# A change to a kernel

A Trainium2 kernel in raw Bass. Each change is traced through the code before it is run; then its result is given, and at the end why.

## The inputs

From the reference program:

~~~python
D_MODEL = 1024
BATCH = 1
SEQ = 512
DEPTH = 2
DEC_BATCH = 8
DEC_SEQ = 8
PAST_LEN = 4096
PAGE_SIZE = 128
CONV_WIDTH = 512
CONV_K = 3
RET_HEADS = 4
RET_DK = 128
RET_DV = 256
RET_QK_WIDTH = RET_HEADS * RET_DK
RET_V_WIDTH = RET_HEADS * RET_DV
RET_CHUNK = 128
MEM_LEN = 256
MEM_HEADS = 4
MEM_HEAD_DIM = 128
MEM_WIDTH = MEM_HEADS * MEM_HEAD_DIM
N_BRANCH = 3
D_FF = 4 * D_MODEL
ROPE_BASE = 10000.0
LN_EPS = 1e-5
GN_EPS = 1e-6
DEEPNORM_ALPHA = (2 * DEPTH) ** 0.25
DEEPNORM_BETA = (8 * DEPTH) ** -0.25
SPLITS = (CONV_WIDTH, CONV_WIDTH, CONV_WIDTH, RET_QK_WIDTH, RET_QK_WIDTH,
          RET_V_WIDTH, RET_V_WIDTH, MEM_WIDTH, N_BRANCH * D_MODEL)
IN_WIDTH = sum(SPLITS)
kernel_name = "hybrid_conv_retention_memory_deepnorm_step"
_drawn_inputs = setup_inputs
def setup_inputs(seed: int = 0) -> dict:
    key = jax.random.key(seed)
    ks = jax.random.split(key, 24)
    f32 = jnp.float32
    nrm = lambda k, shape, scale: jax.random.normal(k, shape, f32) * scale
    return {
        "x_prompt": nrm(ks[0], (BATCH, SEQ, D_MODEL), 1.0),
        "x_sample": nrm(ks[1], (DEC_BATCH, DEC_SEQ, D_MODEL), 1.0),
        "cache_mem_k": nrm(ks[2], (DEPTH, DEC_BATCH, MEM_LEN, MEM_HEADS, MEM_HEAD_DIM), 1.0),
        "cache_mem_v": nrm(ks[3], (DEPTH, DEC_BATCH, MEM_LEN, MEM_HEADS, MEM_HEAD_DIM), 1.0),
        "state_conv": nrm(ks[4], (DEPTH, DEC_BATCH, CONV_K - 1, CONV_WIDTH), 1.0),
        "state_ret": nrm(ks[5], (DEPTH, DEC_BATCH, RET_HEADS, RET_DK, RET_DV), RET_DK ** -0.5),
        "mem_prompt": nrm(ks[6], (BATCH, MEM_LEN, D_MODEL), 1.0),
        "w_in": nrm(ks[7], (DEPTH, D_MODEL, IN_WIDTH), D_MODEL ** -0.5),
        "b_gate": nrm(ks[8], (DEPTH, N_BRANCH * D_MODEL), 0.02),
        "conv_w": nrm(ks[9], (DEPTH, CONV_K, CONV_WIDTH), CONV_K ** -0.5),
        "ret_gn_g": 1.0 + nrm(ks[10], (DEPTH, RET_V_WIDTH), 0.02),
        "w_conv_out": nrm(ks[11], (DEPTH, CONV_WIDTH, D_MODEL), CONV_WIDTH ** -0.5),
        "w_ret_out": nrm(ks[12], (DEPTH, RET_V_WIDTH, D_MODEL), RET_V_WIDTH ** -0.5),
        "w_mem_out": nrm(ks[13], (DEPTH, MEM_WIDTH, D_MODEL), MEM_WIDTH ** -0.5),
        "w_out": nrm(ks[14], (DEPTH, D_MODEL, D_MODEL), DEEPNORM_BETA * D_MODEL ** -0.5),
        "w_mem_kv": nrm(ks[15], (DEPTH, D_MODEL, 2 * MEM_WIDTH), D_MODEL ** -0.5),
        "ln1_g": 1.0 + nrm(ks[16], (DEPTH, D_MODEL), 0.02),
        "ln1_b": nrm(ks[17], (DEPTH, D_MODEL), 0.02),
        "w_up": nrm(ks[18], (DEPTH, D_MODEL, D_FF), D_MODEL ** -0.5),
        "w_down": nrm(ks[19], (DEPTH, D_FF, D_MODEL), DEEPNORM_BETA * D_FF ** -0.5),
        "ln2_g": 1.0 + nrm(ks[20], (DEPTH, D_MODEL), 0.02),
        "ln2_b": nrm(ks[21], (DEPTH, D_MODEL), 0.02),
    }
def setup_inputs(seed=0):
    import zlib
    import numpy as np
    out = dict(_drawn_inputs(seed))
    spreads = {}
    factors = {'b_gate': 8.0, 'ret_gn_g': 8.0}
    for name, (base, spread) in spreads.items():
        noise = np.random.default_rng([zlib.crc32(name.encode()), seed]).standard_normal(out[name].shape)
        drawn = base * np.exp(spread * noise) if base else spread * noise
        out[name] = __import__('jax').numpy.asarray(drawn.astype(out[name].dtype))
    for name, factor in factors.items():
        out[name] = (out[name] * factor).astype(out[name].dtype)
    return out
~~~

## The kernel

This version passes the check below. Parts that the changes do not touch are left out, as marked.

~~~python
import numpy as np
import concourse.bass as bass
from concourse import mybir
F32 = mybir.dt.float32
F32R = mybir.dt.float32r
ALU = mybir.AluOpType
ACT = mybir.ActivationFunctionType
AX = mybir.AxisListType
DEPTH = 2
D = 1024
SEQ, NB, TS = 512, 8, 8
NS = NB * TS
N = NS + SEQ
HALF = N // 2
P = 128
KT = D // P
# ... lines 17 to 28 left out
T_RQK, T_RV, T_RG, T_RO, T_KV, T_MQ, T_CC, T_CH, T_CB = 0, 8, 16, 24, 40, 48, 52, 56, 60
T_AM, T_WO, T_FF, TILES = 64, 96, 104, 168
STATE_RING = 6
SEVEN = ((0, 0), (1, 0), (None, 1), (None, 2), (1, 1), (None, 3), (None, 4))
GRP = NB // 2
GT = GRP * TS
# ... lines 35 to 37 left out
RING = 4
PIECE = KT * P
# ... lines 40 to 74 left out
def layers(nc, xT, memT, kT_cache, v_cache, conv_state, ret_state, w_in, w_conv_out, w_ret_out,
# ... lines 76 to 78 left out
    def place(name, shape, dt, offset=None):
        size = 4 * int(np.prod(shape[1:]))
        if offset is None:
            offset, at[0] = at[0], at[0] + (size + 31) // 32 * 32
        return nc.alloc_sbuf_tensor_at(name, shape, dt, offset=offset)
    def here():
        return at[0]
    stage = place("stage", [P, 2, KT, 2 * P], F32)
    w_hi = place("w_hi", [P, RING, PIECE], F32R)
# ... lines 88 to 91 left out
    b_hi = place("b_hi", [P, KT, N], F32R)
# ... lines 93 to 105 left out
    S = place("S", [P, H, DV], F32, a_r + 8192)
    on = place("on", [P, H, DV], F32, a_r + 12288)
    prod = place("prod", [P, 512], F32, a_r + 16384)
    a_g = here()
# ... lines 110 to 130 left out
    mq = c_at("mq", [P, H, N], F32, 0)
    cc = c_at("cc", [P, H, N], F32, 2304)
# ... lines 133 to 143 left out
    relu = c_at("relu", [P, 2, N], F32, 0)
    relu4 = c_at("relu4", [P, 4, HALF], F32, 0)
    y = c_at("y", [P, KT, N], F32, 2 * N)
    s_hi = c_at("s_hi", [P, 4, 4, HALF], F32R, 2 * N)
    s_lo = c_at("s_lo", [P, 4, 4, HALF], F32R, 2 * N + 16 * HALF)
    x_sums = c_at("x_sum", [P, 2, N], F32, 2 * N + 32 * HALF)
    q_hi = place("q_hi", [P, 4, 4, HALF], F32R, a_bhi)
    q_lo = place("q_lo", [P, 4, 4, HALF], F32R, a_blo)
    s_raw = place("s_raw", [P, 4, HALF], F32, a_g)
    part = place("part", [P, 4, HALF], F32, a_g + 4 * 4 * HALF)
    relu_odd = place("relu_odd", [P, 2, N], F32, a_g + 4 * 8 * HALF)
# ... lines 155 to 160 stand in the diff
    tmp = place("tmp", [P, 2, N], F32)
    hist = place("hist", [P, H, NB, 2], F32)
    tail = place("tail", [P, H, 2 * (NB + 1)], F32)
# ... lines 164 to 188 left out
    gp = nc.alloc_psum_tensor("gp", [P, 4, 512], F32)
    qb = nc.alloc_psum_tensor("qb", [P, 4, 512], F32)
    def pair(par):
        return gp[:, 2 * par:2 * par + 2, 0:HALF]
    COLS = (slice(0, HALF), slice(HALF, N))
    def halves(ap):
        return ap.rearrange("p (a b) -> p a b", a=2)
    sem = nc.alloc_semaphore
    split_done = sem("split_done")
    tile_done = sem("tile_done")
    pair_free = [sem(f"pair_free{i}") for i in range(2)]
    stage_full = [sem(f"stage_full{i}") for i in range(2)]
    hi_done = sem("hi_done")
# ... lines 202 to 231 left out
    mq_ready = sem("mq_ready")
    cc_in = sem("cc_in")
# ... lines 234 to 237 left out
    b_ready = sem("b_ready")
# ... lines 239 to 243 left out
    d_ready, sq_ready, sq_added = sem("d_ready"), sem("sq_ready"), sem("sq_added")
    half_sq = [sem(f"half_sq{h}") for h in range(2)]
    half_sq_added = [sem(f"half_sq_added{h}") for h in range(2)]
    half_sum = [sem(f"half_sum{h}") for h in range(2)]
# ... lines 248 to 253 left out
    s_made, s_high, s_split = sem("s_made"), sem("s_high"), sem("s_split")
    b12_in, t_made, t_high, t_split = sem("b12_in"), sem("t_made"), sem("t_high"), sem("t_split")
    raw_high, raw_split = sem("raw_high"), sem("raw_split")
    prod_done, part_in, quarter_made = sem("prod_done"), sem("part_in"), sem("quarter_made")
    act_made, act_high = sem("act_made"), sem("act_high")
# ... lines 259 to 261 left out
        eng.wait_ge(side_full[bank], use(l, bank, tag))
    def drained(eng, l, bank, tag):
        eng.wait_ge(side_free[bank], use(l, bank, tag) + 1)
# ... lines 265 to 279 stand in the diff
        return stage[:, p % 2, 4 * k_half:4 * k_half + 4, column * P:(column + 1) * P]
    def pair_landed(eng, l, g, p):
        t = first_tile(g) + 2 * p
        eng.wait_ge(stage_full[p % 2], l * (TILES * 4) + (t - t % 4) * 4 + 16)
    def seven_free(eng, l, g, p, n):
        if p == 0:
            tile_is_done(eng, l, first_tile(g) - 4 + n // 2)
        else:
            eng.wait_ge(prod_done, 7 * pair_no(l, g, p - 1) + n + 1)
    def t_sum(i):
        return qb[:, i, :].rearrange("p (k c) -> p k c", k=4)
    def relu_of(p):
        return (relu, relu_odd)[p % 2]
# ... lines 293 to 295 left out
    def _(sp):
        def load(l, t, half, src):
            sp.wait_ge(split_done, l * TILES + t + 2)
            rows = src.shape[0] * src.shape[1] // P
            sp.dma_start(stage[:, half, 0:rows, :], src.rearrange("l (k p) c -> p (l k) c", p=P)).then_inc(stage_full[half], 16)
# ... lines 301 to 340 left out
        for h in range(2):
            for k in range(KT):
                sp.wait_ge(y_ready[h], k + 1)
                sp.dma_start(yT[k * P:(k + 1) * P, COLS[h]], y[:, k, COLS[h]]).then_inc(y_out, 16)
# ... lines 345 to 351 left out
    def _(pool):
        pool.sem_inc(split_done, RING)
        def split_four(l, first, rows=(KT, KT), high_made=False, behind=None):
            n = l * TILES + first
            for s in range(RING):
                if behind is None:
                    pool.wait_ge(tile_done, n + s + 1)
                else:
                    pool.wait_ge(prod_done, 7 * behind[1] + min(2 * s + 2, 7))
                    if s == 1 and behind[0]:
                        for i in (1, 0):
                            hidden_low(l, behind[0], 2, i)
                if s % 2 == 0 and not high_made:
                    pool.wait_ge(stage_full[s // 2], l * (TILES * 4) + first * 4 + 16)
                pool.sem_inc(split_begun, 1)
                nk = rows[s // 2]
                raw = stage[:, s // 2, 0:nk, (s % 2) * P:(s % 2 + 1) * P]
                hi, lo = (w[:, s, 0:nk * P].rearrange("p (k c) -> p k c", k=nk) for w in (w_hi, w_lo))
                if not high_made:
                    nc.gpsimd.tensor_scalar(hi, raw, 1.0, 1.0, ALU.mult, ALU.mult).then_inc(hi_done, 1)
                pool.wait_ge(hi_done, n + s + 1)
                for k in range(0, nk, 2):
                    ins = nc.gpsimd.tensor_tensor(lo[:, k:k + 2, :], raw[:, k:k + 2, :],
                                                  hi[:, k:k + 2, :].bitcast(F32), ALU.subtract)
                ins.then_inc(split_done, 1)
        def raw_low(l, g, p, i):
            n = (0, 1, 4)[i]
            q = pair_no(l, g, p)
            raw = quarter(p, *SEVEN[n])
            hi, lo = seven_slot(w_hi, n), seven_slot(w_lo, n)
            pool.wait_ge(raw_high, 3 * q + i + 1)
# ... lines 383 to 385 left out
            ins.then_inc(raw_split, 1)
        def hidden_low(l, g, p, i):
            pool.wait_ge(act_high, 2 * hidden_no(l, g, p) + 2 - i)
# ... lines 389 to 395 stand in the diff
                raw_low(l, g, p, 1)
                if g and p >= 2:
                    hidden_low(l, g, p - 2, 0)
                raw_low(l, g, p, 2)
                pool.wait_ge(raw_split, 3 * pair_no(l, g, p) + 3)
                pool.wait_ge(t_made, 4 * pair_no(l, g, p) + 4)
                pool.sem_inc(hi_done, 2)
                pool.sem_inc(split_done, 2)
        def layer(l, last):
            with pool.Fori(0, T_KV // RING - 1) as it:
# ... lines 406 to 424 stand in the diff
                hi, lo = (w[:, q // 4 * 2:q // 4 * 2 + 2, k * P:(k + 1) * P] for w in (w_hi, w_lo))
                ins = nc.gpsimd.tensor_tensor(lo, stage[:, q // 4, k, :].rearrange("p (s c) -> p s c", s=2),
                                              hi.bitcast(F32), ALU.subtract)
            ins.then_inc(first_split, 1)
            if q % 4 == 3:
                pool.wait_ge(first_split, q + 1)
                pool.sem_inc(stage_full[q // 4], 16)
                pool.sem_inc(hi_done, 2)
                pool.sem_inc(split_done, 2)
# ... lines 434 to 440 left out
    def _(pe):
        mm = nc.tensor.matmul
        pe.sem_inc(tile_done, RING)
        def product(l, t, half_t, i, hi, lo, nk=KT, wait_k=None, within=None):
            pe.wait_ge(split_done, l * TILES + t + 1 + RING)
            pe.wait_ge(pair_free[i % 2], l * (TILES // 2) + half_t + 1)
            n, last = 0, None
            for k in range(nk):
                if wait_k is not None:
                    wait_k(k)
                for w, x in ((w_hi, hi), (w_hi, lo), (w_lo, hi)):
                    for half in range(2):
                        last = mm(gp[:, 2 * (i % 2) + half, 0:HALF], w[:, i % 4, k * P:(k + 1) * P],
                                  x(k, half), start=(n == 0), stop=(n == 3 * nk - 1))
                    n += 1
                if within is not None and k == nk // 2 - 1:
                    within()
            last.then_inc(tile_done, 1)
        def half_product(l, t, part):
            i = t % 2
            if part == 0:
                pe.wait_ge(split_done, l * TILES + t + 1 + RING)
                pe.wait_ge(pair_free[i], l * (TILES // 2) + t // 2 + 1)
# ... lines 464 to 480 left out
        def four_a(l, t, ks_between):
# ... lines 482 to 502 left out
            for j in (2, 3):
                may_start_a(l, t, j)
                half_rows(j, 0, *X, range(KT)).then_inc(half_done, 1)
        def four_b(l, t, bank_free):
# ... lines 507 to 514 left out
            for j in (2, 3):
                pe.wait_ge(bank_free, l * 4 + j + 1)
                half_rows(j, 1, *X, range(KT)).then_inc(tile_done, 1)
# ... lines 518 to 536 left out
        X = (tiles_of(x_hi), tiles_of(x_lo))
# ... lines 538 to 543 left out
        def average(bank, rows, start=True, stop=True):
            last = f32(qb[:, bank, 0:HALF], per_d, rows, start=start, stop=stop)
            if stop:
                last.then_inc(side_full[bank], 1)
        def norm_shift(l, x):
            pe.wait_ge(shift_sum, l * 2 + x + 1)
            for h in range(2):
                take(l, h, ("shift", x))
# ... lines 552 to 570 stand in the diff
            return f32(out, in_, ident[0:p, 0:p])
        for l in range(DEPTH):
            four_a(l, T_RQK, ks_between=lambda: norm_stats(l - 1, 1, 1) if l else None)
            four_b(l, T_RQK, rot_a)
            for i in range(4, 8):
                product(l, T_RQK + i, (T_RQK + i) // 2, i, *X)
            pe.wait_ge(short_in, l + 1)
            with pe.Fori(0, 2) as j:
                for i in (0, 2):
                    pe.wait_ge(split_done, l * TILES + j * 4 + T_RV + i + 2 + RING)
                    for t in (1, 2, 3, 4, 0):
                        first = 0 if t == 0 else NS + (t - 1) * P
                        if t == 1:
                            pe.wait_ge(pair_free[0], l * (TILES // 2) + j * 2 + (T_RV + i) // 2 + 1)
                        elif t == 0:
                            pe.wait_ge(pair_free[1], l * (TILES // 2) + j * 2 + (T_RV + i) // 2 + 1)
# ... lines 587 to 606 left out
            def scores(c):
                cols = slice(NS + c * P, NS + (c + 1) * P)
# ... lines 609 to 750 left out
            for i in range(4):
                t = T_KV + i
                pe.wait_ge(split_done, l * TILES + t + 1 + RING)
                pe.wait_ge(pair_free[i % 2], l * (TILES // 2) + t // 2 + 1)
# ... lines 755 to 761 left out
            for i in (0, 2):
                t = T_KV + 4 + i
                pe.wait_ge(split_done, l * TILES + t + 2 + RING)
                pe.wait_ge(pair_free[i // 2], l * (TILES // 2) + (T_KV + 4) // 2 + 1)
# ... lines 766 to 773 left out
            def seven_products(g, p):
# ... lines 775 to 780 left out
                def one(n, bank, rows, start):
                    hi, lo = rows
                    for k in range(4):
                        for m, (w, x) in enumerate(((w_hi, hi), (w_hi, lo), (w_lo, hi))):
                            last = mm(gp[:, bank, 0:HALF], seven_slot(w, n)[:, k, :], x[k], start=(start and k == m == 0),
                                      stop=(k == 3 and m == 2), **({} if start else {"skip_group_check": True}))
                    last.then_inc(prod_done, 1)
                pe.wait_ge(raw_split, 3 * q + 1)
                pe.wait_ge(pair_free[0], l * (TILES // 2) + half_t + 1)
                one(0, a, rows_of(0, 0), True)
# ... lines 791 to 797 stand in the diff
                pe.wait_ge(t_split, 4 * q + 2)
                pe.wait_ge(part_in, 4 * q + 1)
                one(3, a, rows_sum(1), False)
                pe.wait_ge(raw_split, 3 * q + 3)
                pe.wait_ge(part_in, 4 * q + 2)
                one(4, c, rows_sum(3), False)
                pe.wait_ge(t_split, 4 * q + 3)
                pe.wait_ge(part_in, 4 * q + 3)
                one(5, a, rows_sum(2), False)
                pe.wait_ge(t_split, 4 * q + 4)
# ... lines 808 to 814 stand in the diff
                    product(l, j * 4 + T_MQ + i, j * 2 + (T_MQ + i) // 2, i, *X)
            Z = (tiles_of(b_hi, 0), tiles_of(b_lo, 0))
            Y = (tiles_of(b_hi, 4), tiles_of(b_lo, 4))
            def gate_of(n, within=None):
                t = T_AM + 4 * (n // 2) + n % 2
                product(l, t, t // 2, n % 2, *X, within=within)
            def out_of(n):
                t = T_AM + 4 * (n // 2) + 2 + n % 2
                product(l, t, t // 2, 2 + n % 2, *(Y if n >= KT else Z), nk=4)
            pe.wait_ge(mq_ready, l * 4 + 4)
# ... lines 825 to 957 left out
    def _(act):
        act_fn = nc.scalar.activation
        for p in range(KT // 2):
            rows = slice(2 * p * P, (2 * p + 2) * P)
            act.dma_start(r[:, 2 * p:2 * p + 2, COLS[0]],
                          xT[rows, COLS[0]].rearrange("(k p) c -> p k c", p=P)).then_inc(x_in[0][p], 16)
        for q in range(KT):
            act.wait_ge(first_in[q], 16)
            hi = w_hi[:, q // 4 * 2:q // 4 * 2 + 2, q % 4 * 2 * P:(q % 4 + 1) * 2 * P]
            act_fn(hi.rearrange("p s (k c) -> p k s c", k=2),
                   stage[:, q // 4, q % 4 * 2:q % 4 * 2 + 2, :].rearrange("p k (s c) -> p k s c", s=2),
                   ACT.Copy).then_inc(first_hi, 1)
        def free_pair(ins, i):
            ins.then_inc(pair_free[i % 2], 1)
        def gate_tile(l, t, i, br, tile):
            tile_is_done(act, l, t)
# ... lines 974 to 979 stand in the diff
                return act_fn(dst[64:P, 1], src(slice(0, 64)), ACT.Copy)
            def rot_first_half(l, j):
                act.wait_ge(half_done, l * 16 + j + 1)
                act.wait_ge(rot_done, l * 8 + 2)
                turn(l, j, lambda p: gp[p, j, 0:HALF], rot4[:, j]).then_inc(rot_a, 1)
# ... lines 985 to 989 left out
            act_fn(x_short[:, :, NS:2 * NS], x_lo[:, :, 0:NS].bitcast(F32), ACT.Copy).then_inc(short_in, 1)
# ... lines 991 to 993 left out
            for j in range(4):
                tile_is_done(act, l, T_RQK + j)
                act.wait_ge(rot_a_done, l * 4 + j + 1)
                turn(l, j, lambda p: gp[p, j, 0:HALF], rot4[:, j]).then_inc(rot_in, 1)
                act.wait_ge(rot_in, l * 8 + j + 1)
                act.sem_inc(pair_free[j // 2], 1)
            for i in range(4, 8):
# ... lines 1001 to 1006 left out
                act.sem_inc(pair_free[i % 2], 1)
# ... lines 1008 to 1013 left out
            for i in range(4):
                cols = slice(i * 2 * P, (i + 1) * 2 * P)
                act.wait_ge(values_done, l * 4 + i + 1)
                act_fn(v[:, 1:5, cols], gp[:, 0:2, :].rearrange("p a (b c) -> p (a b) c", b=2), ACT.Copy).then_inc(v_ready, 1)
                act.wait_ge(v_ready, l * 4 + i + 1)
                act.sem_inc(pair_free[0], 1)
                tile_is_done(act, l, T_RV + 2 * i + 1)
                act_fn(v_low[:, cols], gp[NS:P, 2, 0:2 * P], ACT.Copy).then_inc(v_low_in, 1)
            def sigmoid(i):
                tile_is_done(act, l, T_RG + i)
                if i >= 2:
                    act.wait_ge(pair_free[i % 2], l * (TILES // 2) + (T_RG + i - 2) // 2 + 2)
# ... lines 1026 to 1081 left out
            act.dma_start(mt_raw[:, :, :], memT.rearrange("(k p) m -> p k m", p=P)).then_inc(mem_in, 16)
            for i in range(STATE_RING):
                act.wait_ge(s_out_done[i], (l + 1) * 16 * state_loads(i))
            for i in range(4):
# ... lines 1086 to 1154 stand in the diff
                tile_is_done(act, l, T_KV + i)
                act_fn(km[:, i, :], gp[:, 2 * (i % 2), 0:ML], ACT.Copy).then_inc(km_ready, 1)
# ... lines 1157 to 1175 stand in the diff
                          tail[:, :, :].rearrange("p a b -> p (a b)")).then_inc(tail_out, 16)
            def cache_in(i):
                src = (kT_cache[bass.ds(l, 1), i, :, :].rearrange("l p c -> (l p) c") if i < NB else
# ... lines 1179 to 1190 left out
            def conv_gate(n):
                t = T_AM + 4 * (n // 2) + n % 2
                if n >= 4:
                    act.wait_ge(pair_free[n % 2], l * (TILES // 2) + (t - 8 + 2) // 2 + 2)
# ... lines 1195 to 1205 left out
            def transposed(h):
                b0 = 2 * (h % 2)
                for m in range(2):
# ... lines 1209 to 1211 left out
                    act_fn(pT[:, m, :], qb[:, b0 + m, :], ACT.Copy).then_inc(side_free[b0 + m], 1)
# ... lines 1213 to 1241 left out
            act_fn(ov[:, :], qb[:, 1, 0:2 * P], ACT.Copy).then_inc(side_free[1], 1)
# ... lines 1243 to 1246 left out
            for m in range(KT):
                if m == 0:
                    act.wait_ge(m_ready, l * 8 + 8)
                act_fn(r[:, m, :], x_hi[:, m, :].bitcast(F32), ACT.Copy, scale=ALPHA).then_inc(scaled_in, 1)
            def norm(x, start_next):
# ... lines 1252 to 1256 left out
                act_fn(halves(shift[:, :]), qb[:, 0:2, 0:HALF], ACT.Copy, scale=KT / SHIFT_TILES).then_inc(shift_in, 1)
                act.wait_ge(shift_in, n + 1)
                for bank in (0, 1):
                    act.sem_inc(side_free[bank], 1)
                for k in range(4):
                    act.wait_ge(d_ready, n * 4 + k + 1)
                    if k >= 2:
                        act.wait_ge(sq_added, n * 3 + 1)
                    act_fn(sq[:, k % 2, :], r[:, k, :], ACT.Square).then_inc(sq_ready, 1)
                def square(h, k):
                    if h == 0:
                        act.wait_ge(added_a, n * 4 + k - 4 + 1)
                    else:
                        act.wait_ge(pair_free[(k - 4) // 2],
# ... lines 1271 to 1279 stand in the diff
                def root_of(h):
                    act.wait_ge(lvar_in, n * 2 + h + 1)
                    act_fn(var[:, COLS[h]], var[:, COLS[h]], ACT.Sqrt).then_inc(lstd_in, 1)
                def high(h, k):
                    act.wait_ge(y1_ready[h], n * 8 + k + 1)
                    if last:
                        act_fn(y[:, k, COLS[h]], r[:, k, COLS[h]], ACT.Identity, bias=vcol(b + k)).then_inc(y_ready[h], 1)
                    else:
                        act_fn(x_hi[:, k, COLS[h]], r[:, k, COLS[h]], ACT.Identity, bias=vcol(b + k)).then_inc(xh_in[h], 1)
                for k in range(4, 7):
                    square(0, k)
                act_fn(warm[:, :], per_d[:, 0:1], ACT.Sqrt)
# ... lines 1292 to 1305 stand in the diff
                if last:
                    act_fn(racc[:, COLS[1]], qb[:, 1, 0:HALF], ACT.Copy).then_inc(last_mean_in, 1)
                root_of(1)
# ... lines 1309 to 1321 left out
            def relu_first_half(j):
                act.wait_ge(half_done, l * 16 + 8 + j + 1)
                act.wait_ge(hid_ready, l * 32 + 2)
                act_fn(relu4[:, j, :], gp[:, j, 0:HALF], ACT.Relu).then_inc(relu_a, 1)
            act_fn(lb1_scaled[:, :], vec[:, V_LB1:V_LB1 + KT], ACT.Copy, scale=ALPHA).then_inc(lb1_in, 1)
# ... lines 1327 to 1333 left out
            def relu_tile(g, i):
                tile_is_done(act, l, g * 16 + T_FF + i)
                act.wait_ge(hid_ready, l * 32 + i + 1)
                act_fn(halves(relu[:, i % 2, :]), pair(i % 2), ACT.Relu).then_inc(relu_in, 1)
                act.wait_ge(relu_in, l * 8 + i + 1)
                act.sem_inc(pair_free[i % 2], 1)
            for j in range(4):
                tile_is_done(act, l, T_FF + j)
                act.wait_ge(hidden_a, l * 4 + j + 1)
                act_fn(relu4[:, j, :], gp[:, j, 0:HALF], ACT.Relu).then_inc(relu_in, 1)
                act.wait_ge(relu_in, l * 8 + j + 1)
                act.sem_inc(pair_free[j // 2], 1)
# ... lines 1346 to 1364 left out
    def _(dve):
# ... lines 1366 to 1388 left out
        for l in range(DEPTH):
# ... lines 1390 to 1406 left out
            for i in range(4):
                cols = slice(i * 2 * P, (i + 1) * 2 * P)
# ... lines 1409 to 1434 left out
            def decays(c):
                cols = slice(NS + c * P, NS + (c + 1) * P)
# ... lines 1437 to 1458 left out
            def masked_queries():
                link(vec_.memset(q_of[:, :, :, :], 0.0))
                for b in range(NB):
                    cols, own = slice(b * TS, (b + 1) * TS), slice(b % GRP * TS, (b % GRP + 1) * TS)
# ... lines 1463 to 1539 left out
            for g in range(2):
                cols = slice(g * GT, (g + 1) * GT)
# ... lines 1542 to 1556 left out
            def row_sums(g, k):
# ... lines 1558 to 1566 left out
                vec_.tensor_tensor(s_raw[:, 3, :], a12, s_raw[:, 1, :], ALU.subtract).then_inc(s_made, 1)
            def row_sums_low(g, k):
                hi, lo = sums_of(g)
                dve.wait_ge(s_high, l * 8 + 4 * g + k + 1)
                vec_.tensor_tensor(lo[:, :, k, :], s_raw[:, :, :], hi[:, :, k, :].bitcast(F32),
                                   ALU.subtract).then_inc(s_split, 1)
                dve.wait_ge(s_split, l * 8 + 4 * g + k + 1)
            def weight_sum(g, p, i):
                q = pair_no(l, g, p)
                minus = vec_.tensor_tensor
                if i == 1:
                    pair_landed(dve, l, g, p)
                    dve.wait_ge(b12_in, q + 1)
                    ins = minus(t_sum(0), t_sum(2), quarter(p, 0, 0), ALU.subtract)
                elif i == 2:
                    ins = minus(t_sum(1), quarter(p, 1, 1), t_sum(0), ALU.subtract)
                elif i == 3:
                    ins = minus(t_sum(2), quarter(p, 1, 1), t_sum(2), ALU.subtract)
                else:
                    ins = minus(t_sum(3), quarter(p, 1, 0), t_sum(1), ALU.subtract)
                ins.then_inc(t_made, 1)
                dve.wait_ge(t_made, 4 * q + i)
            def sum_low(g, p, i):
                q, n = pair_no(l, g, p), (2, 3, 5, 6)[i - 1]
                dve.wait_ge(t_high, 4 * q + i)
                vec_.tensor_tensor(seven_slot(w_lo, n), t_sum(i - 1), seven_slot(w_hi, n).bitcast(F32),
                                   ALU.subtract).then_inc(t_split, 1)
            def quarter_out(g, p, which):
# ... lines 1595 to 1600 left out
                dve.wait_ge(prod_done, 7 * q + n)
                dve.wait_ge(part_in, 4 * q + parts)
                vec_.tensor_tensor(t[:, column, COLS[half]], part[:, i, :], gp[:, bank, 0:HALF],
                                   ALU.add).then_inc(quarter_made, 1)
                dve.wait_ge(quarter_made, 4 * q + which + 1)
# ... lines 1606 to 1613 stand in the diff
                    if more:
                        sum_low(g, p + 1, 1)
                        weight_sum(g, p + 1, 2)
                        weight_sum(g, p + 1, 3)
                        sum_low(g, p + 1, 2)
                        weight_sum(g, p + 1, 4)
                    quarter_out(g, p, 1)
                    quarter_out(g, p, 2)
                    done(p, 1)
                    if more:
                        sum_low(g, p + 1, 3)
                    quarter_out(g, p, 3)
# ... lines 1626 to 1646 stand in the diff
                us = u[:, 0:NB * (TS + 2)].rearrange("p (b t) -> p b t", b=NB)
                upr = u[:, NB * (TS + 2):PAD]
                tile_is_done(dve, l, T_CH + i)
                dve.wait_ge(cc_in, l * 4 + i + 1)
# ... lines 1651 to 1653 left out
                c3 = cc[:, i, :]
                link(vec_.tensor_tensor(us[:, :, 2:TS + 2], gp[:, b0, 0:NS].rearrange("p (b t) -> p b t", b=NB),
# ... lines 1656 to 1659 left out
                dve.wait_ge(pair_free[i % 2], l * (TILES // 2) + (T_CH + i) // 2 + 2)
# ... lines 1661 to 1671 left out
            for i in range(4):
                tile_is_done(dve, l, T_CB + i)
                vec_.tensor_tensor(halves(cc[:, i, :]), pair(i % 2), halves(cc[:, i, :]), ALU.mult).then_inc(pair_free[i % 2], 1)
                dve.wait_ge(pair_free[i % 2], l * (TILES // 2) + (T_CB + i) // 2 + 2)
                split(b_hi[:, i, :], b_lo[:, i, :], cc[:, i, :]).then_inc(z_ready, 1)
# ... lines 1677 to 1753 left out
            def norm(x, ahead):
# ... lines 1755 to 1783 left out
                def half_sums(h, k):
                    ins = add_sum(k, COLS[h])
                    if k == KT - 2:
                        ins.then_inc(half_sum[h], 1)
                    else:
                        link(ins)
                def half_square(h, k):
                    dve.wait_ge(half_sq[h], n * 4 + k - 4 + 1)
                    vec_.tensor_tensor(sqacc[:, COLS[h]], sqacc[:, COLS[h]], sq[:, k % 2, COLS[h]],
                                       ALU.add).then_inc(half_sq_added[h], 1)
                    dve.wait_ge(half_sq_added[h], n * 3 + k - 4 + 1)
# ... lines 1795 to 1819 left out
                def finished(h):
                    low(h, KT - 1)
                    dve.wait_ge(y1_ready[h], n * 8 + 8)
                    for bank in (h, 2 + h):
                        dve.sem_inc(side_free[bank], 1)
# ... lines 1825 to 1841 left out
                dve.sem_inc(d_ready, 1)
# ... lines 1843 to 1847 left out
                dve.sem_inc(d_ready, 1)
# ... lines 1849 to 1854 left out
                half_sums(0, 4)
                add_half(0, 5)
                half_sums(0, 5)
                half_square(0, 4)
                add_half(0, 6)
                half_sums(0, 6)
                half_square(0, 5)
                half_square(0, 6)
# ... lines 1863 to 1881 stand in the diff
                    normal(0, 4)
                    normal(0, 5)
                    variance(1)
# ... lines 1885 to 1909 left out
            def hidden(i, t, cols):
                link(vec_.tensor_tensor(t, t, t, ALU.mult))
                link(vec_.tensor_copy(b_hi[:, i, cols], t))
                return vec_.tensor_tensor(b_lo[:, i, cols], t, b_hi[:, i, cols].bitcast(F32), ALU.subtract)
            def down(g, m):
                tile_is_done(dve, l, g * 16 + T_FF + 8 + m)
                vec_.tensor_tensor(halves(r[:, m, :]), halves(r[:, m, :]), pair(m % 2),
                                   ALU.add).then_inc(pair_free[m % 2], 1)
            def squared(p, i):
# ... lines 1919 to 1925 stand in the diff
                    vec_.tensor_tensor(b_lo[:, 6 + i, :], relu_odd[:, i, :], b_hi[:, 6 + i, :].bitcast(F32),
                                       ALU.subtract).then_inc(hid_ready, 1)
            for j in range(4):
                dve.wait_ge(relu_a, l * 4 + j + 1)
                hidden(j, relu4[:, j, :], COLS[0]).then_inc(hidden_a, 1)
            for j in range(4):
                dve.wait_ge(relu_in, l * 8 + j + 1)
                hidden(j, relu4[:, j, :], COLS[1]).then_inc(hid_ready, 1)
            for i in range(4, 8):
                dve.wait_ge(relu_in, l * 8 + i + 1)
                hidden(i, relu[:, i % 2, :], slice(0, N)).then_inc(hid_ready, 1)
# ... lines 1937 to 2024 left out
~~~

## The check

Each version is built for the chip and then run in the instruction-level simulator with its race detector on. The run must end, and the outputs must be finite and agree with the reference within bounds. A version can fail by a data race, a semaphore race, a deadlock, NaN or inf, wrong values, a read of memory that it has not written, or a refusal by the build. The simulator fills memory that was never written with NaN and refuses most reads of bytes that still belong to an earlier tile.

## Change 1, to the kernel above

~~~diff
--- before.py
+++ after.py
@@ -155,6 +155,7 @@
     shift = c_at("shift", [P, N], F32, 9728)
     racc, dacc, sqacc, var = (place(n, [P, N], F32, a_g + 4 * N * i)
                               for i, n in enumerate(("racc", "dacc", "sqacc", "var")))
+    sq_more = place("sq_more", [P, HALF], F32, a_g + 16 * N)
     sq = place("sq", [P, 2, N], F32, a_g + 20 * N)
     table_sb = place("table_sb", [P, K_ALL], F32)
     vec = place("vec", [P, V_ALL], F32)
@@ -265,15 +266,21 @@
     def tile_is_done(eng, l, t):
         eng.wait_ge(tile_done, l * TILES + t + 1 + RING)
     def pair_no(l, g, p):
-        return (l * 4 + g) * 4 + p
+        return l * 14 + (4 * g - 2 if g else 0) + p
     def hidden_no(l, g, p):
         return (l * 3 + g - 1) * 4 + p
+    def pairs(g):
+        return 4 if g else 2
     def first_tile(g):
-        return T_FF + 16 * g if g else T_MQ
+        return T_FF + 16 * g if g else T_CC
     def sums_of(g):
         return (s_hi, s_lo) if g else (q_hi, q_lo)
     def out_of_pair(g, p):
-        return (relu, relu_odd)[p % 2] if g else (mq, cc)[p // 2][:, 2 * (p % 2):2 * (p % 2) + 2, :]
+        return (relu, relu_odd)[p % 2] if g else cc[:, 2 * p:2 * p + 2, :]
+    def square_of(h, k):
+        if h == 1 and k >= 6:
+            return var[:, COLS[1]] if k == 6 else sq_more[:, :]
+        return sq[:, k % 2, COLS[h]]
     def seven_slot(w, n):
         return w[:, n // 2, n % 2 * 4 * P:(n % 2 + 1) * 4 * P].rearrange("p (k c) -> p k c", k=4)
     def quarter(p, k_half, column):
@@ -389,7 +396,7 @@
             nc.gpsimd.tensor_tensor(b_lo[:, 2 * p + i, :], relu_of(p)[:, i, :], b_hi[:, 2 * p + i, :].bitcast(F32),
                                     ALU.subtract).then_inc(hid_ready, 1)
         def seven_splits(l, g):
-            for p in range(4):
+            for p in range(pairs(g)):
                 raw_low(l, g, p, 0)
                 if g and p >= 2:
                     hidden_low(l, g, p - 2, 1)
@@ -406,19 +413,23 @@
                 split_four(l, it * RING + RING)
             with pool.Fori(0, 2) as it:
                 split_four(l, it * RING + T_KV, high_made=True)
+            split_four(l, T_MQ)
             seven_splits(l, 0)
-            split_four(l, T_CH, behind=(0, pair_no(l, 0, 3)))
+            split_four(l, T_CH, behind=(0, pair_no(l, 0, 1)))
             split_four(l, T_CB)
             with pool.Fori(0, (T_WO - T_AM) // RING) as it:
                 split_four(l, it * RING + T_AM, rows=(KT, KT // 2))
-            with pool.Fori(0, (T_FF + 16 - T_WO) // RING) as it:
-                split_four(l, it * RING + T_WO)
+            split_four(l, T_WO)
+            split_four(l, T_WO + 4)
+            split_four(l, T_FF, high_made=True)
+            with pool.Fori(1, 4) as it:
+                split_four(l, it * RING + T_FF)
             for g in range(1, 4):
                 seven_splits(l, g)
                 split_four(l, T_FF + 16 * g + 8, behind=(g, pair_no(l, g, 3)))
                 split_four(l, T_FF + 16 * g + 12)
             if not last:
-                split_four(l, TILES)
+                split_four(l, TILES, high_made=True)
         for q in range(KT):
             pool.wait_ge(first_hi, q + 1)
             for k in (q % 4 * 2, q % 4 * 2 + 1):
@@ -552,19 +563,28 @@
                 average(h, racc[:, COLS[h]])
         def norm_stats(l, x, h):
             n, cols = l * 2 + x, COLS[h]
-            pe.wait_ge(half_sum[h], n + 1)
+            if h == 0:
+                pe.wait_ge(half_sum[h], n + 1)
+            else:
+                pe.wait_ge(sq_added, n * 3 + 3)
             take(l, h, ("mean", x))
             average(h, dacc[:, cols], stop=False)
-            pe.wait_ge(half_sq_added[h], n * 3 + 3)
+            if h == 0:
+                pe.wait_ge(half_sq_added[h], n * 3 + 3)
             take(l, 2 + h, ("sq", x))
             average(2 + h, sqacc[:, cols], stop=False)
             if h == 0:
                 pe.wait_ge(added_a, n * 4 + 4)
             else:
+                for k in range(4, KT - 1):
+                    pe.wait_ge(pair_free[(k - 4) // 2], l * (TILES // 2) + (T_WO + 4, TILES - 4)[x] // 2 + 1 + k % 2 + 1)
+                    average(h, r[:, k, cols], start=False, stop=False)
+                    pe.wait_ge(half_sq[h], n * 4 + k - 4 + 1)
+                    average(2 + h, square_of(h, k), start=False, stop=False)
                 pe.wait_ge(pair_free[1], l * (TILES // 2) + (T_FF, TILES)[x] // 2 + 1)
             average(h, r[:, KT - 1, cols], start=False)
             pe.wait_ge(half_sq[h], n * 4 + 4)
-            average(2 + h, sq[:, (KT - 1) % 2, cols], start=False)
+            average(2 + h, square_of(h, KT - 1), start=False)
         def transpose(out, in_, p=P):
             return nc.tensor.transpose(out, in_, ident[0:p, 0:p])
         def flip(out, in_, p=P):
@@ -791,7 +811,7 @@
                 pe.wait_ge(raw_split, 3 * q + 2)
                 pe.wait_ge(pair_free[1], l * (TILES // 2) + half_t + 1)
                 one(1, b, rows_of(1, 0), True)
-                if p == 0 and g < 2:
+                if g < 2 and p == 0:
                     pe.wait_ge(s_split, l * 8 + 4 * g + 4)
                 pe.wait_ge(t_split, 4 * q + 1)
                 one(2, c, rows_sum(0), True)
@@ -808,7 +828,9 @@
                 pe.wait_ge(quarter_made, 4 * q + 1)
                 one(6, b, rows_of(1, 1), True)
                 pe.sem_inc(tile_done, 2)
-            for p in range(4):
+            for i in range(4):
+                product(l, T_MQ + i, (T_MQ + i) // 2, i, *X)
+            for p in range(2):
                 seven_products(0, p)
             with pe.Fori(2, 4) as j:
                 for i in range(4):
@@ -974,6 +996,69 @@
             ins = act_fn(halves(gate[:, i, :]), pair(i % 2), ACT.Sigmoid, bias=vcol(V_BG + br * KT + tile))
             free_pair(ins, i)
         for l in range(DEPTH):
+            def sums_high(g, k):
+                act.wait_ge(s_made, l * 8 + 4 * g + k + 1)
+                if k:
+                    act.wait_ge(s_split, l * 8 + 4 * g + k)
+                act_fn(sums_of(g)[0][:, :, k, :], s_raw[:, :, :], ACT.Copy).then_inc(s_high, 1)
+            def raw_to_bank(g, p):
+                q = pair_no(l, g, p)
+                pair_landed(act, l, g, p)
+                if q:
+                    act.wait_ge(t_split, 4 * q - 1)
+                act_fn(t_sum(2), quarter(p, 0, 1), ACT.Copy).then_inc(b12_in, 1)
+            def seven_high(g, p, n):
+                q = pair_no(l, g, p)
+                seven_free(act, l, g, p, n)
+                k_half, i = SEVEN[n]
+                if k_half is not None:
+                    act_fn(seven_slot(w_hi, n), quarter(p, k_half, i), ACT.Copy).then_inc(raw_high, 1)
+                else:
+                    act.wait_ge(t_made, 4 * q + i)
+                    act_fn(seven_slot(w_hi, n), t_sum((0, 1, 2, 3)[i - 1]), ACT.Copy).then_inc(t_high, 1)
+            def keep_part(q, n, bank, i):
+                act.wait_ge(prod_done, 7 * q + n + 1)
+                if q:
+                    act.wait_ge(quarter_made, 4 * (q - 1) + 4)
+                act_fn(part[:, i, :], gp[:, bank, 0:HALF], ACT.Copy).then_inc(part_in, 1)
+            def hidden_high(g, p, i):
+                act.wait_ge(act_made, 2 * hidden_no(l, g, p) + 2 - i)
+                act_fn(b_hi[:, 2 * p + i, :], relu_of(p)[:, i, :], ACT.Copy).then_inc(act_high, 1)
+            def seven_aside(g):
+                for p in range(pairs(g)):
+                    q, a, more = pair_no(l, g, p), (0, 3)[p % 2], p < pairs(g) - 1
+                    if more:
+                        raw_to_bank(g, p + 1)
+                    keep_part(q, 0, a, 0)
+                    if more:
+                        seven_high(g, p + 1, 0)
+                    if g and p:
+                        hidden_high(g, p - 1, 0)
+                    if more:
+                        seven_high(g, p + 1, 1)
+                    keep_part(q, 2, 1, 1)
+                    if more:
+                        seven_high(g, p + 1, 2)
+                    keep_part(q, 3, a, 2)
+                    if more:
+                        seven_high(g, p + 1, 3)
+                        seven_high(g, p + 1, 4)
+                    keep_part(q, 5, a, 3)
+                    if more:
+                        seven_high(g, p + 1, 5)
+                    if g:
+                        hidden_high(g, p, 1)
+                    if more:
+                        seven_high(g, p + 1, 6)
+            def weights_high(t):
+                s = t % RING
+                tile_is_done(act, l, t - RING)
+                if s == 0:
+                    act.wait_ge(hi_done, l * TILES + t)
+                if s % 2 == 0:
+                    act.wait_ge(stage_full[s // 2], l * (TILES * 4) + (t - s) * 4 + 16)
+                act_fn(w_hi[:, s, :].rearrange("p (k c) -> p k c", k=KT),
+                       stage[:, s // 2, :, (s % 2) * P:(s % 2 + 1) * P], ACT.Copy).then_inc(hi_done, 1)
             def turn(l, j, src, dst):
                 act_fn(dst[:, 0], src(slice(0, P)), ACT.Copy)
                 act_fn(dst[0:64, 1], src(slice(64, P)), ACT.Copy)
@@ -1086,69 +1171,6 @@
                 if i == 0:
                     act.wait_ge(pair_free[1], l * (TILES // 2) + (T_RO + 7) // 2 + 2)
                 gate_tile(l, T_RO + 8 + i, i, 1, 4 + i)
-            def sums_high(g, k):
-                act.wait_ge(s_made, l * 8 + 4 * g + k + 1)
-                if k:
-                    act.wait_ge(s_split, l * 8 + 4 * g + k)
-                act_fn(sums_of(g)[0][:, :, k, :], s_raw[:, :, :], ACT.Copy).then_inc(s_high, 1)
-            def raw_to_bank(g, p):
-                q = pair_no(l, g, p)
-                pair_landed(act, l, g, p)
-                if q:
-                    act.wait_ge(t_split, 4 * q - 1)
-                act_fn(t_sum(2), quarter(p, 0, 1), ACT.Copy).then_inc(b12_in, 1)
-            def seven_high(g, p, n):
-                q = pair_no(l, g, p)
-                seven_free(act, l, g, p, n)
-                k_half, i = SEVEN[n]
-                if k_half is not None:
-                    act_fn(seven_slot(w_hi, n), quarter(p, k_half, i), ACT.Copy).then_inc(raw_high, 1)
-                else:
-                    act.wait_ge(t_made, 4 * q + i)
-                    act_fn(seven_slot(w_hi, n), t_sum((0, 1, 2, 3)[i - 1]), ACT.Copy).then_inc(t_high, 1)
-            def keep_part(q, n, bank, i):
-                act.wait_ge(prod_done, 7 * q + n + 1)
-                if q:
-                    act.wait_ge(quarter_made, 4 * (q - 1) + 4)
-                act_fn(part[:, i, :], gp[:, bank, 0:HALF], ACT.Copy).then_inc(part_in, 1)
-            def hidden_high(g, p, i):
-                act.wait_ge(act_made, 2 * hidden_no(l, g, p) + 2 - i)
-                act_fn(b_hi[:, 2 * p + i, :], relu_of(p)[:, i, :], ACT.Copy).then_inc(act_high, 1)
-            def seven_aside(g):
-                for p in range(4):
-                    q, a, more = pair_no(l, g, p), (0, 3)[p % 2], p < 3
-                    if more:
-                        raw_to_bank(g, p + 1)
-                    keep_part(q, 0, a, 0)
-                    if more:
-                        seven_high(g, p + 1, 0)
-                    if g and p:
-                        hidden_high(g, p - 1, 0)
-                    if more:
-                        seven_high(g, p + 1, 1)
-                    keep_part(q, 2, 1, 1)
-                    if more:
-                        seven_high(g, p + 1, 2)
-                    keep_part(q, 3, a, 2)
-                    if more:
-                        seven_high(g, p + 1, 3)
-                        seven_high(g, p + 1, 4)
-                    keep_part(q, 5, a, 3)
-                    if more:
-                        seven_high(g, p + 1, 5)
-                    if g:
-                        hidden_high(g, p, 1)
-                    if more:
-                        seven_high(g, p + 1, 6)
-            def weights_high(t):
-                s = t % RING
-                tile_is_done(act, l, t - RING)
-                if s == 0:
-                    act.wait_ge(hi_done, l * TILES + t)
-                if s % 2 == 0:
-                    act.wait_ge(stage_full[s // 2], l * (TILES * 4) + (t - s) * 4 + 16)
-                act_fn(w_hi[:, s, :].rearrange("p (k c) -> p k c", k=KT),
-                       stage[:, s // 2, :, (s % 2) * P:(s % 2 + 1) * P], ACT.Copy).then_inc(hi_done, 1)
             for i in range(4):
                 weights_high(T_KV + i)
             for i in range(4):
@@ -1157,19 +1179,25 @@
                 act.wait_ge(km_ready, l * 8 + i + 1)
                 act.sem_inc(pair_free[i % 2], 1)
                 weights_high(T_KV + 4 + i)
-                sums_high(0, i)
-            act.wait_ge(b_ready, l * 9 + 9)
-            raw_to_bank(0, 0)
             for i in (0, 2):
                 tile_is_done(act, l, T_KV + 5 + i)
                 for m in range(2):
                     act_fn(vm[:, m, i * P:(i + 2) * P], gp[:, i + m, 0:2 * P], ACT.Copy).then_inc(km_ready, 1)
                     act.wait_ge(km_ready, l * 8 + 4 + i + m + 1)
                     act.sem_inc(pair_free[i // 2], 1)
-                for n in ((0, 1, 2, 3) if i == 0 else (4, 5, 6)):
-                    seven_high(0, 0, n)
             act.dma_start(kT_new[bass.ds(l, 1), :, :, :].rearrange("l p h m -> (l p) h m"), km[:, :, :]).then_inc(km_out, 16)
             act.dma_start(v_new[bass.ds(l, 1), :, :].rearrange("l (m p) c -> p (l m) c", p=P), vm[:, :, :]).then_inc(km_out, 16)
+            for i in range(4):
+                sums_high(0, i)
+                if i == 1:
+                    act.wait_ge(b_ready, l * 9 + 9)
+                    raw_to_bank(0, 0)
+                tile_is_done(act, l, T_MQ + i)
+                act_fn(halves(mq[:, i, :]), pair(i % 2), ACT.Copy).then_inc(mq_ready, 1)
+                act.wait_ge(mq_ready, l * 4 + i + 1)
+                act.sem_inc(pair_free[i % 2], 1)
+                for n in ((0, 1), (2, 3), (4, 5), (6,))[i]:
+                    seven_high(0, 0, n)
             seven_aside(0)
             act.wait_ge(z_ready, l * 4 + 4)
             act.dma_start(conv_new[bass.ds(l, 1), :, :].rearrange("l p c -> (l p) c"),
@@ -1271,9 +1299,9 @@
                                     l * (TILES // 2) + (T_WO + 4, TILES - 4)[x] // 2 + 1 + k % 2 + 1)
                     if k < 6:
                         act.wait_ge(sq_added, n * 3 + k - 2)
-                    else:
+                    elif h == 0:
                         act.wait_ge(half_sq_added[h], n * 3 + k - 5)
-                    act_fn(sq[:, k % 2, COLS[h]], r[:, k, COLS[h]], ACT.Square).then_inc(half_sq[h], 1)
+                    act_fn(square_of(h, k), r[:, k, COLS[h]], ACT.Square).then_inc(half_sq[h], 1)
                 def mean_square(h):
                     filled(act, l, h, ("mean", x))
                     act_fn(shift[:, COLS[h]], qb[:, h, 0:HALF], ACT.Square).then_inc(mean_sq_in, 1)
@@ -1292,14 +1320,21 @@
                 square(0, 7)
                 mean_square(0)
                 root_of(0)
+                def ahead(j):
+                    if not last:
+                        weights_high((T_FF, TILES)[x] + j)
                 square(1, 4)
+                ahead(0)
                 high(0, 0)
                 square(1, 5)
+                ahead(1)
                 high(0, 1)
                 square(1, 6)
+                ahead(2)
                 high(0, 2)
                 high(0, 3)
                 square(1, 7)
+                ahead(3)
                 for k in range(4, 6 if last else KT):
                     high(0, k)
                 mean_square(1)
@@ -1606,8 +1641,8 @@
                 if which % 2:
                     dve.sem_inc(pair_free[which // 2], 1)
             def seven_aside(g, done):
-                for p in range(4):
-                    more = p < 3
+                for p in range(pairs(g)):
+                    more = p < pairs(g) - 1
                     if more:
                         weight_sum(g, p + 1, 1)
                     quarter_out(g, p, 0)
@@ -1626,21 +1661,24 @@
                     done(p, 0)
                     if more:
                         sum_low(g, p + 1, 4)
-            def queries_or_gates(p, i):
+            def gates_out(p, i):
                 if i == 0:
-                    dve.sem_inc((mq_ready, cc_in)[p // 2], 2)
+                    dve.sem_inc(cc_in, 2)
             for k in range(4):
                 row_sums(0, k)
                 row_sums_low(0, k)
-            weight_sum(0, 0, 1)
-            sum_low(0, 0, 1)
-            weight_sum(0, 0, 2)
-            weight_sum(0, 0, 3)
-            sum_low(0, 0, 2)
-            weight_sum(0, 0, 4)
+                if k == 1:
+                    weight_sum(0, 0, 1)
+                elif k == 2:
+                    sum_low(0, 0, 1)
+                    weight_sum(0, 0, 2)
+                    weight_sum(0, 0, 3)
+                elif k == 3:
+                    sum_low(0, 0, 2)
+                    weight_sum(0, 0, 4)
             sum_low(0, 0, 3)
             sum_low(0, 0, 4)
-            seven_aside(0, queries_or_gates)
+            seven_aside(0, gates_out)
             dve.wait_ge(hist_in, l * 16 + 16)
             for i in range(4):
                 u = up[:, i % 2, :]
@@ -1863,19 +1901,13 @@
                 add_half(0, 7)
                 variance(0)
                 add_half(1, 4)
-                half_sums(1, 4)
                 inverse(0)
                 centre(0, 0)
                 normal(0, 0)
                 add_half(1, 5)
-                half_square(1, 4)
-                half_sums(1, 5)
                 normal(0, 1)
                 add_half(1, 6)
-                half_square(1, 5)
-                half_sums(1, 6)
                 normal(0, 2)
-                half_square(1, 6)
                 normal(0, 3)
                 add_half(1, 7)
                 if last:
@@ -1919,7 +1951,7 @@
                 t = relu_of(p)[:, i, :]
                 vec_.scalar_tensor_tensor(t, t, 0.0, t, ALU.max, ALU.mult).then_inc(act_made, 1)
             def up_projection(g):
-                seven_aside(g, lambda p, i: squared(p, i))
+                seven_aside(g, squared)
                 dve.wait_ge(hid_ready, l * 32 + g * 8 + 6 + 2)
                 for i in (1, 0):
                     dve.wait_ge(act_high, 2 * hidden_no(l, g, 3) + 2 - i)
~~~

### Trace

1. Hunks in order.
- `sq_more` placed at a_g+16N.
- `pair_no`, `pairs`, `first_tile(0)=T_CC`, `out_of_pair` and `square_of` redefined: g=0 shrinks from four pairs to two.
- Pool: `split_four(l, T_MQ)` added; T_FF and TILES become `high_made`.
- PE: `norm_stats` for h=1 averages k=4..6 itself; T_MQ becomes four plain products.
- ACT: helpers moved up; `sums_high`, `raw_to_bank(0, 0)` and `seven_high(0, 0, n)` move into a new T_MQ loop; `square` changed; `ahead(j)` added.
- DVE: `gates_out`; weight sums interleaved with row sums; `half_sums(1,*)` and `half_square(1,*)` removed.

2. Space of `sq_more`. N=576, so it covers a_g+9216 to a_g+10368. `var` ends at 9216 and `sq` starts at 11520, so it fits. `relu_odd` (9216 to 13824) overlaps it, as it overlaps `sq`. The next norm's squares follow the down products, which need the hidden splits that read `relu_odd`. Lines 110 to 130, which may place other names there, are left out.

3. Pair numbering. g=0 gives 0,1; g=1 gives 2..5; g=2 gives 6..9; g=3 gives 10..13; layer 1 starts at 14. This is contiguous. `behind=(0, pair_no(l, 0, 1))` names the last g=0 pair. `first_tile(0)` is 52, so `pair_landed` asks 52*4+16=224 for both stage halves in layer 0.

4. `pair_free` around T_MQ, l=0. After tile 47 each stands at 25. Products 48 and 49 ask 25, while 50 and 51 ask 26. ACT adds one per tile, reaching 27. `half_t` is in left-out lines; if it follows `first_tile`, pair 0 asks 26+1=27, which agrees.

5. Norm, h=1. Squares 4 and 5 go to `sq` rows 0 and 1, 6 to `var[:, COLS[1]]`, 7 to `sq_more`: no reuse among them. PE waits `half_sq[h] >= n*4+k-3` for each and the matching `pair_free`; for x=0, k=6 that is 50+1+0+1=52 and the final wait is 53. No printed wait on `half_sum[1]` or `half_sq_added[1]` survives. Whether the third `sq_added` follows the last full-width `dacc` sum lies in left-out lines.

6. `ahead(j)`. `weights_high(104+j)` asks for tile 100+j done. The preceding `square(1, 4+j)` waited for DVE's half-1 addition of that tile, so this can be met. `hi_done >= 104` comes from Pool's split of 100..103. Pool then uses `high_made=True`, and Fori(1,4) covers 108, 112, 116. For x=1 of layer 0, the target 168 matches `split_four(l, TILES, high_made=True)`. Counts agree.

7. New ACT loop, i=0. Does anything make the T_CC weights present before they are read? The order is `sums_high(0, 0)`, `tile_is_done(act, l, 48)`, the `mq` copy, the `mq_ready` wait, then `seven_high(0, 0, 0)` and `(0, 0, 1)`. These read `quarter(0, 0, 0)` and `quarter(0, 1, 0)`, which are `stage[:, 0, 0:4, 0:P]` and `stage[:, 0, 4:8, 0:P]`. `seven_high` has no `pair_landed`; `seven_free` with p=0 waits only for tile 48+n//2=48. The sole ACT wait for the landing is in `raw_to_bank(0, 0)`, which now runs at i==1. Before the change it stood ahead of every `seven_high(0, 0, n)`.

8. Could tile 48 being done imply the landing? Product 48 needs `split_done >= 48+1+4=53`. The load of t=52 waits `split_done >= 54`, meaning tile 49 is split, and then a DMA must complete. So product 48 may finish before that load is issued. ACT's earlier `stage_full` waits reach only 44*4+16=192, not 224. `s_made` for k=0 comes from `row_sums(0, 0)`, before DVE's first printed `pair_landed` at k==1. The other direction is open too: SP waits for Pool's split count, which does not depend on this ACT read. The Trainium skill's DMA page says only the full completion increment shows that data has landed. The DMA write of `stage[:, 0]` and these two ACT reads are therefore unordered.

9. Does the interleave with DVE close? At i=1 ACT does `sums_high(0, 1)`, `raw_to_bank`, the tile 49 copy, then n=2 and n=3. n=3 is `(None, 2)` and waits `t_made >= 2`. DVE at k==1 gives only `weight_sum(0, 0, 1)`, so `t_made` is 1. At k==2 DVE first runs `row_sums_low(0, 2)`, which waits `s_high >= 3`, and only afterwards `weight_sum(0, 0, 2)`. The third `s_high` is ACT's `sums_high(0, 2)` at i=2, behind n=3. ACT waits for DVE and DVE for ACT: a cycle on every schedule.

10. Remaining places. `w_lo` slots: `raw_low` waits `raw_high`, and that follows tile 48 done, so slot 0 is free. The `tile_done` manual increments in `seven_products` come after `pair_free >= 27`, hence after tile 51. Both hold.

11. Weighing. Two faults stand. The cycle of step 9 is certain, but is reached at ACT i=1, n=3, after tile 49. The unordered stage access of step 7 lies one trip earlier, at i=0, and no schedule supplies the missing order; stage half 0 is refilled while Pool and PE are still moving. A detector working on ordering should report it before the engines run dry. If it does not report there, the run stops in the cycle. The forecast is a data race on `stage[:, 0]` between the T_CC load and ACT's first `seven_high`, with deadlock as the close alternative.

Verdict before the run: it fails with a data race (chance of passing: 2 in 100).

### Result

The version failed with a data race.

~~~text
RaceCondition: Single-core race (core 0)
READ(stage_49) without proper synchronization with prior op WRITE(stage_49) that updates stage_full0 to 224, but this READ only waited on stage_full0 >= 208. The prior op is SDMA packets on HWDGE queue of SP (qSPDynamicHW) engines 0,1,2,3,4,5,6,7,8,9,10,11,12,13,14,15 (#38 on engine 0).
Prior Instruction I-200 :  SP DMACopy wait:S[split_done]>=54 out=[dt.float32@stage_49_set:[[4096, 128], [256, 8], [1, 256]]] in=[dt.float32@in_w_in_set+512:[[8192, 128], [1048576, 8], [1, 256]]] queue=qSPDynamicHW mode=Copy oob_is_err=True cce_op=AluOpType.bypass single_packet=False ant_dge_precooked=True  update:S[stage_full0]+=16
Current Instruction I-18812 : ACT Activation wait:S[tile_done]>=53 out=[dt.float32r@w_hi_50_set:[[4096, 128], [1, 512]]] in=[dt.float32@stage_49_set:[[4096, 128], [256, 4], [1, 128]], 0, 1, 0] func=ActivationFunctionType.Copy  update:S[raw_high]++1
~~~

## Trying a fix

Steps 7 and 8 found this: 224 is the SP load's update of `stage_full0` for tile 52, and 208 the read's known landing, tile 48's group (48*4+16). The read is `seven_high(0, 0, 0)`. A repair needs `pair_landed` first; step 9's `t_made` cycle needs n=3 moved behind `sums_high(0, 2)`.

~~~diff
--- before.py
+++ after.py
@@ -1197,5 +1197,7 @@
                 act.wait_ge(mq_ready, l * 4 + i + 1)
                 act.sem_inc(pair_free[i % 2], 1)
-                for n in ((0, 1), (2, 3), (4, 5), (6,))[i]:
+                if i == 0:
+                    pair_landed(act, l, 0, 0)
+                for n in ((0, 1), (2,), (3, 4, 5), (6,))[i]:
                     seven_high(0, 0, n)
             seven_aside(0)
~~~

The wait for 224 precedes both reads, and SP's load needs only tiles up to 49 split, so it can be met. With n=3 at i=2, `s_high` reaches 3 before ACT asks `t_made` 2 and 3; DVE supplies both after `row_sums_low(0, 2)`. At i=3 `t_high` is already 3, so `t_made` 4 follows. The remaining risk is an unseen fault: the earlier `mq` write, or the norm's `sq_added` count, rests on left-out lines. Chance of passing: 72 in 100.

The patched version passed the check.

The run confirms the patch as a whole; neither half ran alone, and it was not run on a chip. It cures the race: `pair_landed` now precedes both reads at i = 0. The regrouping also breaks step 9's cycle. Given up are copies of n = 0 and 1 that start before the landing, and n = 3's place at i = 1. The later `pair_landed` inside `raw_to_bank(0, 0)` is now redundant on ACT.

## Why change 1 failed

The rule, from the Trainium skill's DMA page: data counts as landed only after the full completion increment. In the kernel before the change, ACT's wait for it, inside `raw_to_bank(0, 0)`, stood before every `seven_high(0, 0, n)`. For a raw quarter (n = 0, 1 and 4) `seven_high` itself waits for a free slot, not for the data. On a chip ACT could copy old or half-landed weights into `w_hi`.

The second fault's rule: a wait cannot be met if the increment that it needs lies behind the waiting engine's own later work. No run shows that hang, because the race was reported first.

The trace in hindsight. Steps 7 and 8 decided the result, and step 9's cycle recounts correctly. Step 8's "reach only 192" counts ACT's own `stage_full` waits; the message's 208 adds what comes through Pool's split and tile 48. The patched version lacks the cycle, since n = 3 now follows `sums_high(0, 2)`. Its pass supports the space, numbering and `hi_done` counts in the simulator. Step 4's `half_t` and step 5's third `sq_added` rested on left-out lines; the run showed no fault there.

To carry over. When a change moves a helper that holds the only landing wait for a staged DMA buffer, check every read of that buffer on that engine that used to follow it. When two engines' steps are interleaved anew, list for each trip what each awaits from the other.
